# A change to a kernel

A Trainium2 kernel in Tile. Each change is traced through the code before it is run; then its result is given, and at the end why.

## The inputs

From the reference program:

~~~python
D_MODEL = 2048
BATCH = 1
SEQ = 512
DEPTH = 2
DEC_BATCH = 8
DEC_SEQ = 16
PAST_LEN = 256
CHUNK = 64
N_A = DEPTH // 2
N_B = DEPTH - N_A
EXPAND_A = 2
E_A = EXPAND_A * D_MODEL
POOL_WINDOWS = (2, 4, 8, 16)
N_POOL_GROUPS = len(POOL_WINDOWS)
G_A = E_A // N_POOL_GROUPS
POOL_PAD = max(POOL_WINDOWS) - 1
N_HEADS = 16
HEAD_DIM = D_MODEL // N_HEADS
W_B = N_HEADS * HEAD_DIM
Q_BLOCK = 128
EPS = 1e-6
F_BIAS_MEAN = 3.0
kernel_name = 'yoco_pool_fox_streaming_step'
_drawn_inputs = setup_inputs
def setup_inputs(seed: int = 0) -> dict:
    key = jax.random.key(seed)
    ks = jax.random.split(key, 20)
    f32 = jnp.float32
    nrm = lambda k, s: jax.random.normal(k, s, f32)
    return {
        'x_prompt': nrm(ks[0], (BATCH, SEQ, D_MODEL)),
        'x_sample': nrm(ks[1], (DEC_BATCH, DEC_SEQ, D_MODEL)),
        'cache_k': nrm(ks[2], (DEC_BATCH, PAST_LEN, N_HEADS, HEAD_DIM)),
        'cache_v': nrm(ks[3], (DEC_BATCH, PAST_LEN, N_HEADS, HEAD_DIM)),
        'cache_logf': jax.nn.log_sigmoid(F_BIAS_MEAN + nrm(ks[4], (DEC_BATCH, PAST_LEN, N_HEADS))),
        'state_pool': nrm(ks[5], (N_A, DEC_BATCH, POOL_PAD, E_A)),
        'norm_a': 1.0 + 0.02 * nrm(ks[6], (N_A, D_MODEL)),
        'w_in_a': nrm(ks[7], (N_A, D_MODEL, 2 * E_A)) * D_MODEL ** -0.5,
        'w_grp_a': nrm(ks[8], (N_A, N_POOL_GROUPS, G_A, G_A)) * G_A ** -0.5,
        'scale_a': 1.0 + 0.02 * nrm(ks[9], (N_A, E_A)),
        'w_out_a': nrm(ks[10], (N_A, E_A, D_MODEL)) * E_A ** -0.5,
        'norm_kv': 1.0 + 0.02 * nrm(ks[11], (D_MODEL,)),
        'w_kv': nrm(ks[12], (D_MODEL, 2 * W_B + N_HEADS)) * D_MODEL ** -0.5,
        'b_f': F_BIAS_MEAN + 0.1 * nrm(ks[13], (N_HEADS,)),
        'norm_b': 1.0 + 0.02 * nrm(ks[14], (N_B, D_MODEL)),
        'w_in_b': nrm(ks[15], (N_B, D_MODEL, 2 * W_B)) * D_MODEL ** -0.5,
        'w_out_b': nrm(ks[16], (N_B, W_B, D_MODEL)) * W_B ** -0.5,
        'norm_f': 1.0 + 0.02 * nrm(ks[17], (D_MODEL,)),
    }
def setup_inputs(seed=0):
    import zlib
    import numpy as np
    out = dict(_drawn_inputs(seed))
    spreads = {}
    factors = {'cache_logf': 8.6,
     'norm_a': 2.772,
     'scale_a': 5.918,
     'norm_kv': 2.903,
     'norm_b': 8.0,
     'norm_f': 7.971}
    for name, (base, spread) in spreads.items():
        noise = np.random.default_rng([zlib.crc32(name.encode()), seed]).standard_normal(out[name].shape)
        drawn = base * np.exp(spread * noise) if base else spread * noise
        out[name] = __import__('jax').numpy.asarray(drawn.astype(out[name].dtype))
    for name, factor in factors.items():
        out[name] = (out[name] * factor).astype(out[name].dtype)
    return out
~~~

## The kernel

This version passes the check below. Parts that the changes do not touch are left out, as marked.

~~~python
import numpy as np
from contextlib import ExitStack
import concourse.bass as bass
import concourse.tile as tile
from concourse import mybir
from concourse._compat import with_exitstack
from concourse.masks import make_identity
F32 = mybir.dt.float32
F32R = mybir.dt.float32r
AF = mybir.ActivationFunctionType
ALU = mybir.AluOpType
AX = mybir.AxisListType
PSUM = bass.MemoryType.PSUM
DRAM = bass.MemoryType.DRAM
P = 128
D = 2048
KT = D // P
NP = 512
NB = 8
NI = 16
NS = NB * NI
NT = NP + NS
TT = NT // P
HALF = NT // 2
E_A = 4096
G_A = 1024
PAST = 256
H = 16
PAD = 15
EPS = 1e-6
NEG = -1.0e30
SEG = PAD + NI
UW = PAD + NP + NB * SEG
@with_exitstack
def tile_yoco_step(ctx, tc, i, o):
    nc = tc.nc
# ... lines 37 to 44 stand in the diff
                                channel_multiplier=cm)
    def newton_rsqrt(pool, v, r, shape, tag):
        a = pool.tile(shape, F32, tag=tag, name=tag)
        nc.scalar.activation(a, v, AF.Sqrt)
        nc.vector.reciprocal(r, a)
        nc.vector.tensor_tensor(a, r, r, op=ALU.mult)
        nc.vector.tensor_tensor(a, a, v, op=ALU.mult)
        nc.vector.tensor_scalar(a, a, -0.5, 1.5, op0=ALU.mult, op1=ALU.add)
        nc.vector.tensor_tensor(r, r, a, op=ALU.mult)
    ident = const.tile([P, P], F32, name="ident")
    make_identity(nc, ident)
    inv = const.tile([P, 16], F32, name="inv")
    for t in range(16):
# ... lines 58 to 83 stand in the diff
            try:
                next(work[0])
                return
            except StopIteration:
                work.pop(0)
    def make_ones(pool, tag):
        t = pool.tile([P, P], F32, tag=tag, name="ones")
        nc.vector.memset(t, 1.0)
# ... lines 92 to 101 stand in the diff
            src, scale = loads.pop(0)
            raw = wp.tile([P, 512], F32, tag="raw", name="raw", bufs=4)
            dma(raw.rearrange("p (k n) -> p k n", n=src.shape[-1]), src)
            raws.append([raw, scale])
    def scale_next(n):
        if len(raws) > n and raws[n][1] is not None:
            r = raws[n][0].rearrange("p (k n) -> p k n", n=P)
            nc.vector.tensor_tensor(r, r, raws[n][1].unsqueeze(2).to_broadcast([P, 4, P]), op=ALU.mult)
            raws[n][1] = None
    def split_next():
        if raws:
            scale_next(0)
            hi = wp.tile([P, 512], F32R, tag="whi", name="whi", bufs=3)
            lo = wp.tile([P, 512], F32R, tag="wlo", name="wlo", bufs=3)
            raw = raws.pop(0)[0]
            nc.scalar.activation(hi, raw, AF.Copy)
            scale_next(0)
            nc.vector.tensor_tensor(lo, raw, hi.bitcast(F32), op=ALU.subtract)
            parts.append((hi, lo))
    def prime():
        for _ in range(4):
            fetch()
        split_next()
        fetch()
        split_next()
        fetch()
    def chunk():
        split_next()
        fetch()
        return parts.pop(0)
    def proj(also=None):
        pp = ps.tile([P, 2, 512], F32, tag="mm", name="mmb", bufs=2)
        for c in range(4):
            wh, wl = (w.rearrange("p (k n) -> p k n", n=P) for w in chunk())
            for k in range(4):
                kk = 4 * c + k
                mm3(pp, wh[:, k, :], wl[:, k, :], xh[:, kk, :], xl[:, kk, :], kk == 0, kk == KT - 1)
                if kk % 2:
                    if also is not None and kk > 1:
                        next(also, None)
# ... lines 142 to 152 stand in the diff
    for h in range(H):
        queue(wkv, h * P, nkv_c)
        queue(wkv, D + h * P, nkv_c)
        if 0 < h < H - 1:
            queue(winb, D + (h - 1) * P, nb_c)
        queue(winb, h * P, nb_c)
    for h in (H - 2, H - 1):
# ... lines 160 to 439 stand in the diff
        Fq = pb.tile([P, 4, H], F32, name="Fq")
        FqS = pb.tile([P, H], F32, name="FqS")
        scP = dram.tile([H, NP], F32, name="scP")
        scC = dram.tile([P, PAST], F32, name="scC")
        scN = dram.tile([H, NS], F32, name="scN")
        def rows_of(dst, t):
            for j in range(4):
                js = slice(32 * j, 32 * j + 32)
                store(dst[:, js].rearrange("(i r) c -> r i c", r=32), t[js])
        def key_rows(h, kt):
            kn = pb.tile([P, NT // 32, 32], F32, tag="kn", name="kn")
            nc.vector.transpose(kn.rearrange("p i c -> p (i c)"), kt)
            rows_of(o["k_prompt"][0, :, h, :], kn[:, : NP // 32])
            yield
            rows_of(o["k_sample"][:, :, h, :].rearrange("b s d -> (b s) d"), kn[:, NP // 32 :])
        def k_block(h, pp=None):
            if pp is None:
                pp = proj()
            kt = pb.tile([P, NT], F32, tag="kt", name="kt", bufs=2)
            nc.vector.tensor_tensor(halves(kt), pp[:, :, :HALF], halves(R), op=ALU.mult)
            kh = pb.tile([P, NP], F32R, tag="kh", name="kh")
            kl = pb.tile([P, NP], F32R, tag="kl", name="kl")
            split(kh, kl, kt[:, :NP])
            return kt, kh, kl
        def v_block(h, kt):
            pp = proj(key_rows(h, kt))
            vt = pb.tile([P, NT], F32, tag="vt", name="vt")
# ... lines 467 to 483 left out
        def forget(pi, wr):
            bf = pi.tile([P, H], F32, name="bf")
            dma(bf, i["b_f"].partition_broadcast(P))
            ones = make_ones(pi, "ones")
# ... lines 488 to 525 left out
            pl = ps.tile([P, 2, 512], F32, tag="mm", name="pl", bufs=2)
# ... lines 527 to 644 left out
        def attn(h, kt, kh, kl, v, q_, fk, kc, vc):
# ... lines 646 to 695 left out
            pr = [pk2.tile([P, (t + 1) * P], F32, tag=f"p{t}", name="pr") for t in range(4)]
# ... lines 697 to 730 left out
            pt3 = pk2.tile([P, P], F32, tag="p0", name="pt3")
# ... lines 732 to 744 left out
            po = psb.tile([P, 512], F32, tag="s", name="po", bufs=2)
# ... lines 746 to 767 left out
        with tc.tile_pool(name="pi", bufs=1) as pi:
# ... lines 769 to 782 left out
        pk2 = ctx2.enter_context(tc.tile_pool(name="pk2", bufs=1))
        og = big.tile([P, H, NT], F32, tag="acc", name="og")
# ... lines 785 to 801 left out
    oh = big.tile([P, H, NT], F32R, tag="xh", name="oh")
    ol = big.tile([P, H, NT], F32R, tag="xl", name="ol")
    yn = big.tile([P, TT, D], F32, tag="acc", name="yn")
    with tc.tile_pool(name="pc", bufs=1) as pc, tc.tile_pool(name="psc", bufs=1, space=PSUM) as psc:
        nf = pc.tile([P, D], F32, name="nf")
        dma(nf, i["norm_f"].partition_broadcast(P))
        ssq = pc.tile([P, TT, 4], F32, name="ssq")
        def mmx(out, t, wh, wl, k, first, last, passes=(0, 1, 2)):
            ts = slice(t * P, (t + 1) * P)
# ... lines 811 to 813 left out
        def rows_done(out, t, n):
            y = yn[:, t, n * 512 : (n + 1) * 512]
            nc.vector.tensor_tensor(y, out, y, op=ALU.add)
            junk = pc.tile([P, 512], F32, tag="junk", name="junk", bufs=2)
            nc.scalar.activation(junk, y, AF.Square, accum_out=ssq[:, t, n : n + 1])
            nc.vector.tensor_tensor(y, y, nf[:, n * 512 : (n + 1) * 512], op=ALU.mult)
        def sum_rows(t):
            pre = pc.tile([P, 1], F32, tag="pre", name="pre", bufs=2)
            nc.vector.tensor_reduce(pre, ssq[:, t, :3], axis=AX.X, op=ALU.add)
            nc.vector.tensor_scalar(pre, pre, 1.0 / D, EPS, op0=ALU.mult, op1=ALU.add)
            return pre
        def finish_rows(t, pre):
            last = ssq[:, t, 3:]
            a, v, r = (pc.tile([P, 1], F32, tag=g, name=g, bufs=2) for g in ("a", "v", "r"))
            nc.scalar.activation(a, last, AF.Sqrt, scale=1.0 / D, bias=pre)
            nc.vector.scalar_tensor_tensor(v, last, 1.0 / D, pre, op0=ALU.mult, op1=ALU.add)
            nc.vector.reciprocal(r, a)
            nc.vector.scalar_tensor_tensor(a, r, r, v, op0=ALU.mult, op1=ALU.mult)
            nc.vector.tensor_scalar(a, a, -0.5, 1.5, op0=ALU.mult, op1=ALU.add)
            nc.vector.tensor_tensor(r, r, a, op=ALU.mult)
            dst = o["y_prompt"][0][t * P : (t + 1) * P, :] if t < 4 else o["y_sample"].rearrange("b s d -> (b s) d")
            for q, (c0, c1) in enumerate(((0,512),(512,1024),(1024,2048))):
                y = yn[:, t, c0:c1]
                if q % 2:
                    nc.scalar.activation(y, y, AF.Copy, scale=r)
                else:
                    nc.vector.tensor_scalar_mul(y, y, r)
                store(dst[:, c0:c1], y)
        def load_stream(n):
# ... lines 843 to 850 stand in the diff
            cs = slice(n * 512, (n + 1) * 512)
            u = [ps.tile([P, 2, 512], F32, tag="mm", name="mmf", bufs=2) for _ in range(2)]
            f = psc.tile([P, 512], F32, tag="f", name="f", bufs=2)
            outs = [u[0][:, 0, :], u[0][:, 1, :], u[1][:, 0, :], u[1][:, 1, :], f]
            if n < 3:
                ws = []
                if n == 0:
                    for q in range(4):
                        load_stream(q)
                for k in range(H):
                    if n == 0:
                        split(oh[:, k, :], ol[:, k, :], og[:, k, :])
                        wh, wl = (w.unsqueeze(1) for w in chunk())
                    else:
                        wh, wl = wchunk(woutb[:, k, cs].unsqueeze(1), 1, 512)
                    if k < H - 2:
                        for passes in ((0,), (1,), (2,)) if n + k == 0 else ((0, 1, 2),):
                            for t in range(TT):
                                mmx(outs[t], t, wh[:, 0], wl[:, 0], k, k == 0, False, passes)
                    else:
                        ws.append((wh, wl, k))
                for t in range(TT):
                    for wh, wl, k in ws:
                        mmx(outs[t], t, wh[:, 0], wl[:, 0], k, False, k == H - 1)
                    rows_done(outs[t], t, n)
            else:
                fh = pc.tile([P, H, 512], F32R, tag="fh", name="fh")
                fl = pc.tile([P, H, 512], F32R, tag="fl", name="fl")
                for k in range(H):
                    raw = wp.tile([P, 1, 512], F32, tag="raw", name="raw", bufs=4)
# ... lines 881 to 903 left out
    for name, shape in _OUTS:
# ... lines 905 to 909 left out
~~~

## The check

Each version is built for the chip and then run in the instruction-level simulator with its race detector on. The run must end, and the outputs must be finite and agree with the reference within bounds. A version can fail by a data race, a semaphore race, a deadlock, NaN or inf, wrong values, a read of memory that it has not written, or a refusal by the build. The simulator fills memory that was never written with NaN and refuses most reads of bytes that still belong to an earlier tile. Tile gives a tile its slot at its first write; tiles of one tag take their slots in the order in which the code first writes them, while other ready work may be reordered; a deadlock over slots is found when the kernel is built.

## Change 1, to the kernel above

~~~diff
--- before.py
+++ after.py
@@ -37,8 +37,6 @@
     dma = nc.sync.dma_start
     store = nc.sync.dma_start
     const = ctx.enter_context(tc.tile_pool(name="const", bufs=1))
-    big = ctx.enter_context(tc.tile_pool(name="big", bufs=1))
-    wp = ctx.enter_context(tc.tile_pool(name="wp", bufs=1))
     dram = ctx.enter_context(tc.tile_pool(name="dram", bufs=1, space=DRAM))
     def csel(t, view, pattern, op, fill, base, cm):
         nc.gpsimd.affine_select(out=view, in_=view, pattern=pattern, compare_op=op, fill=fill, base=base,
@@ -58,26 +56,11 @@
         nc.vector.memset(inv[:, t : t + 1], 1.0 / (t + 1))
     cols = const.tile([P, 80], F32, name="cols")
     na_c, sc_c, nkv_c, nb_c = cols[:, 0:16], cols[:, 16:48], cols[:, 48:64], cols[:, 64:80]
-    R = const.tile([P, NT], F32, name="R")
-    ps = ctx.enter_context(tc.tile_pool(name="ps", bufs=1, space=PSUM))
     def split(hi, lo, x, pin=False):
         a = nc.scalar.activation(hi, x, AF.Copy)
         if pin:
             tc.keep_in_program_order(a)
         nc.vector.tensor_tensor(lo, x, hi.bitcast(F32), op=ALU.subtract)
-    def wchunk(src, nk, nn, scale=None, pin=False):
-        raw = wp.tile([P, nk, nn], F32, tag="raw", name="raw", bufs=4)
-        dma(raw, src)
-        if scale is not None:
-            nc.vector.tensor_tensor(raw, raw, scale.unsqueeze(2).to_broadcast([P, nk, nn]), op=ALU.mult)
-        hi = wp.tile([P, nk, nn], F32R, tag="whi", name="whi", bufs=3)
-        lo = wp.tile([P, nk, nn], F32R, tag="wlo", name="wlo", bufs=3)
-        split(hi, lo, raw, pin)
-        return hi, lo
-    def mm3(acc_, wh, wl, xh, xl, first, last):
-        for w, x, f, l in ((wh, xh, first, False), (wh, xl, False, False), (wl, xh, False, last)):
-            for s in range(2):
-                nc.tensor.matmul(acc_[:, s, :HALF], w, x[:, s * HALF : (s + 1) * HALF], start=f, stop=l)
     work = []
     def tick():
         while work:
@@ -92,10 +75,340 @@
         return t
     def halves(t):
         return t.rearrange("p (s n) -> p s n", s=2)
+    def transpose(out, x, n=P):
+        nc.tensor.transpose(out, x, ident[:n, :n])
+    win = i["w_in_a"][0].rearrange("(kt p) n -> p kt n", p=P)
+    wkv = i["w_kv"].rearrange("(kt p) n -> p kt n", p=P)
+    winb = i["w_in_b"][0].rearrange("(kt p) n -> p kt n", p=P)
+    woutb = i["w_out_b"][0].rearrange("(kt p) n -> p kt n", p=P)
+    wout = i["w_out_a"][0].rearrange("(kt p) n -> p kt n", p=P)
+    PROD = (("m1", 1, 1), ("m6", 6, 6), ("m5", 5, 4), ("m7", 4, 5), ("m2", 3, 3), ("m3", 7, 2), ("m4", 2, 7))
+    xacc = [dram.tile([2 * P, NT], F32, name=f"xacc{j}") for j in range(8)]
+    dscr = [dram.tile([2 * P, NT], F32, name=f"dscr{j}") for j in range(16)]
+    gscr = [dram.tile([2 * P, NT], F32, name=f"gscr{j}") for j in range(16)]
+    def pair_rows(t):
+        return t.rearrange("(k p) n -> p k n", p=P)
+    ordered = ctx.enter_context(ExitStack())
+    ordered.enter_context(tc.manual_schedule(engines={mybir.EngineType.PE}))
+    with ExitStack() as sa:
+        psa = sa.enter_context(tc.tile_pool(name="psa", bufs=1, space=PSUM))
+        xs = sa.enter_context(tc.tile_pool(name="xs", bufs=1))
+        wa = sa.enter_context(tc.tile_pool(name="wa", bufs=1))
+        def tbank():
+            return psa.tile([P, 512], F32, tag="t", name="tb")
+        def xtile(shape, dt, name):
+            return xs.tile(shape, dt, tag="xs", name=name, bufs=16)
+        loads, raws, parts = [], [], []
+        def fetch():
+            if loads:
+                w8 = wa.tile([P, 2, 8, P], F32, tag="w8", name="w8", bufs=3)
+                dma(w8[:, :, :4, :].rearrange("p a s n -> p a (s n)").rearrange("p a (b n) -> p a b n", b=2),
+                    loads.pop(0).rearrange("p (a b) n -> p a b n", b=2))
+                raws.append(w8)
+        def prep():
+            if raws:
+                w8 = raws.pop(0)
+                nc.vector.tensor_tensor(w8[:, :, 4:6, :], w8[:, :, 1:3, :], w8[:, :, 0:1, :].to_broadcast([P, 2, 2, P]),
+                                        op=ALU.subtract)
+                nc.vector.tensor_tensor(w8[:, :, 6, :], w8[:, :, 5, :], w8[:, :, 1, :], op=ALU.add)
+                nc.vector.tensor_tensor(w8[:, :, 7, :], w8[:, :, 6, :], w8[:, :, 3, :], op=ALU.subtract)
+                wh = wa.tile([P, 2, 7, P], F32R, tag="wh", name="wh", bufs=2)
+                wl = wa.tile([P, 2, 7, P], F32R, tag="wl", name="wl", bufs=2)
+                split(wh, wl, w8[:, :, 1:, :])
+                parts.append((wh, wl))
+        def queue(src, nkt):
+            for s in range(nkt // 4):
+                loads.append(src[:, 4 * s : 4 * s + 4, :])
+        def pair(kps, hook=None):
+            pp = {m: psa.tile([P, 512], F32, tag=m, name=m)[:, :HALF] for m, _, _ in PROD}
+            for s in range(len(kps) // 2):
+                wh, wl = parts.pop(0)
+                prep()
+                fetch()
+                for kk in range(2):
+                    kp = 2 * s + kk
+                    h, l = kps[kp]
+                    for m, a, b in PROD:
+                        for q, (w, x) in enumerate(((wh, h), (wh, l), (wl, h))):
+                            nc.tensor.matmul(pp[m], w[:, kk, a - 1, :], x[:, b - 1, :], start=kp + q == 0,
+                                             stop=kp == len(kps) - 1 and q == 2)
+                    if hook is not None:
+                        hook(kp)
+                    tick()
+            return pp
+        def combine(pp, dst):
+            def put(name, x, p, op):
+                for out, c in dst(name):
+                    nc.vector.tensor_tensor(out, x[:, c], pp[p][:, c], op=op) if len(out.shape) == 2 else \
+                        nc.vector.tensor_tensor(out, x[:, c].rearrange("p (b s) -> p b s", s=NI),
+                                                pp[p][:, c].rearrange("p (b s) -> p b s", s=NI), op=op)
+            v, u, e = (cm_.tile([P, HALF], F32, tag=f"c{x}", name=f"c{x}") for x in "vue")
+            nc.scalar.activation(v, pp["m1"], AF.Copy)
+            nc.vector.tensor_tensor(u, v, pp["m6"], op=ALU.add)
+            nc.vector.tensor_tensor(e, u, pp["m5"], op=ALU.subtract)
+            put("c22", e, "m7", ALU.subtract)
+            nc.vector.tensor_tensor(u, u, pp["m7"], op=ALU.subtract)
+            put("c11", v, "m2", ALU.add)
+            put("c12", e, "m3", ALU.subtract)
+            put("c21", u, "m4", ALU.subtract)
+        WHERE = {"c22": 0, "c21": 1, "c12": 2, "c11": 3}
+        def into(x4):
+            return lambda name: [(x4[:, WHERE[name], :], slice(0, HALF))]
+        def x4tile(name="x4"):
+            return cm_.tile([P, 4, HALF], F32, tag="x4", name=name, bufs=2)
+        def tbuild(x4, t, eng=None):
+            eng = eng or nc.vector
+            h = xtile([P, 7, HALF], F32R, "xh")
+            l = xtile([P, 7, HALF], F32R, "xl")
+            eng.tensor_tensor(t[:, 0, :], x4[:, 0, :], x4[:, 1, :], op=ALU.subtract)
+            nc.scalar.activation(h[:, 0:3, :], x4[:, 1:4, :], AF.Copy)
+            eng.tensor_tensor(t[:, 1, :], x4[:, 2, :], x4[:, 0, :], op=ALU.add)
+            eng.tensor_tensor(t[:, 2, :], x4[:, 2, :], t[:, 0, :], op=ALU.add)
+            nc.vector.tensor_tensor(l[:, 0:3, :], x4[:, 1:4, :], h[:, 0:3, :].bitcast(F32), op=ALU.subtract)
+            eng.tensor_tensor(t[:, 3, :], t[:, 2, :], x4[:, 3, :], op=ALU.subtract)
+            nc.scalar.activation(h[:, 3:7, :], t, AF.Copy)
+            nc.vector.tensor_tensor(l[:, 3:7, :], t, h[:, 3:7, :].bitcast(F32), op=ALU.subtract)
+            return h, l
+        def u_cols(g, p):
+            c0 = g * G_A + p * 2 * P
+            return win[:, :, c0 : c0 + 2 * P]
+        def g_cols(g, p):
+            c0 = E_A + g * G_A + p * 2 * P
+            return win[:, :, c0 : c0 + 2 * P]
+        gp = [(g, p) for g in range(4) for p in range(4)]
+        units = [("u", *gp[0])]
+        for n in range(1, 16):
+            units += [("u", *gp[n]), ("g", *gp[n - 1])]
+        units += [("g", *gp[15])]
+        for kind, g, p in units:
+            queue((u_cols if kind == "u" else g_cols)(g, p), KT)
+        for g in range(4):
+            wg = i["w_grp_a"][0, g].rearrange("(kt p) n -> p kt n", p=P)
+            for p in range(4):
+                queue(wg[:, :, p * 2 * P : (p + 1) * 2 * P], 8)
+            for c in range(8):
+                queue(wout[:, g * 8 : g * 8 + 8, c * 2 * P : (c + 1) * 2 * P], 8)
+        kps = []
+        with tc.tile_pool(name="p0", bufs=1) as p0:
+            turned = ["m1", "m6", "m5", "m7", "m2", "m3", "m4"]
+            nbank = [0]
+            def bank(name):
+                nbank[0] += 1
+                return psa.tile([P, 4, P], F32, tag=turned[nbank[0] % 7], name=name)
+            def load_rows(names, c0):
+                rows = p0.tile([96, P], F32, tag="rows", name="rows")
+                r0 = 0
+                for nm in names:
+                    v = i[nm] if len(i[nm].shape) == 1 else i[nm][0]
+                    n = v.shape[0] // P
+                    dma(rows[r0 : r0 + n, :], v.rearrange("(r c) -> r c", c=P))
+                    r0 += n
+                pc = tbank()
+                transpose(pc[:, :r0], rows[:r0, :], r0)
+                nc.vector.tensor_copy(cols[:, c0 : c0 + r0], pc[:, :r0])
+            idle = p0.tile([P, P], F32, name="idle")
+            nc.vector.memset(idle, 0.0)
+            warm = bank("warm")
+            for _ in range(8):
+                nc.tensor.matmul(warm[:, 0, :], idle, idle, start=True, stop=True)
+            ssq = p0.tile([P, TT, 2], F32, name="ssq")
+            xt = []
+            for t in range(TT):
+                x = xtile([P, D], F32, "xt")
+                src = i["x_prompt"][0][t * P : (t + 1) * P, :] if t < 4 else i["x_sample"].rearrange("b s d -> (b s) d")
+                for q in range(2):
+                    dma(x[:, q * 1024 : (q + 1) * 1024], src[:, q * 1024 : (q + 1) * 1024])
+                xt.append(x)
+                if t == 0:
+                    load_rows(("norm_a",), 0)
+                    fetch()
+                if t == 2:
+                    fetch()
+            load_rows(("scale_a", "norm_kv", "norm_b"), 16)
+            x4s = [xtile([P, 4, HALF], F32, "x4") for _ in range(8)]
+            fetch()
+            for t in range(TT):
+                ts = slice(t * P, (t + 1) * P)
+                for q in range(2):
+                    junk = p0.tile([P, 1024], F32, tag="junk", name="junk")
+                    nc.scalar.activation(junk, xt[t][:, q * 1024 : (q + 1) * 1024], AF.Square, accum_out=ssq[:, t, q : q + 1])
+                v = p0.tile([P, 1], F32, tag="v", name="v", bufs=2)
+                nc.vector.tensor_reduce(v, ssq[:, t, :], axis=AX.X, op=ALU.add)
+                nc.vector.tensor_scalar(v, v, 1.0 / D, EPS, op0=ALU.mult, op1=ALU.add)
+                rs = p0.tile([P, 1], F32, tag="rs", name="rs", bufs=2)
+                newton_rsqrt(p0, v, rs, [P, 1], "nr")
+                st = xtile([P, KT, P], F32, "st")
+                for q in range(4):
+                    b = bank("tr")
+                    for j in range(4):
+                        transpose(b[:, j, :], xt[t][:, (4 * q + j) * P : (4 * q + j + 1) * P])
+                    nc.scalar.activation(st[:, 4 * q : 4 * q + 4, :], b, AF.Copy)
+                for j in range(8):
+                    store(pair_rows(xacc[j])[:, :, ts], st[:, 2 * j : 2 * j + 2, :])
+                nc.vector.tensor_scalar_mul(xt[t], xt[t], rs)
+                for q in range(4):
+                    b = bank("tn")
+                    for j in range(4):
+                        transpose(b[:, j, :], xt[t][:, (4 * q + j) * P : (4 * q + j + 1) * P])
+                    for j in range(2):
+                        ks = slice(4 * q + 2 * j, 4 * q + 2 * j + 2)
+                        nc.vector.tensor_tensor(x4s[2 * q + j].rearrange("p (k s) n -> p k (s n)", k=2)[:, :, ts],
+                                                b[:, 2 * j : 2 * j + 2, :],
+                                                na_c[:, ks].unsqueeze(2).to_broadcast([P, 2, P]), op=ALU.mult)
+                if t == 2:
+                    prep()
+            prep()
+            for j in range(8):
+                tt = p0.tile([P, 4, HALF], F32, tag="tt", name="tt", bufs=2)
+                kps.append(tbuild(x4s[j], tt, nc.gpsimd if j % 2 else None))
+        cm_ = sa.enter_context(tc.tile_pool(name="cm_", bufs=1))
+        last = [None]
+        with tc.tile_pool(name="pu", bufs=1) as pu:
+            def u_pair(g, p):
+                c0 = g * G_A + p * 2 * P
+                w = 2 << g
+                if p == 0:
+                    last[0] = pu.tile([P, 8, PAD], F32, tag="pp", name="last")
+                lst = last[0]
+                st = pu.tile([NB * PAD, 2 * P], F32, tag="st", name="st")
+                dma(st, i["state_pool"][0].rearrange("b s e -> (b s) e")[:, c0 : c0 + 2 * P])
+                ubs = [pu.tile([P, UW], F32, tag="ub", name="ub", bufs=2) for _ in range(2)]
+                segs = [ub[:, PAD + NP :].rearrange("p (b s) -> p b s", s=SEG) for ub in ubs]
+                def states(kp):
+                    if kp == 6:
+                        pv = tbank()
+                        for b in range(2):
+                            transpose(pv[:, b * P : b * P + NB * PAD], st[:, b * P : (b + 1) * P], NB * PAD)
+                        for b in range(2):
+                            nc.gpsimd.memset(ubs[b][:, :PAD], 0.0)
+                            nc.scalar.activation(segs[b][:, :, :PAD],
+                                                 pv[:, b * P : b * P + NB * PAD].rearrange("p (b s) -> p b s", s=PAD), AF.Copy)
+                pp = pair(kps, states)
+                def dst(name):
+                    b = WHERE[name] // 2
+                    if WHERE[name] % 2 == 0:
+                        return [(ubs[b][:, PAD : PAD + HALF], slice(0, HALF))]
+                    return [(ubs[b][:, PAD + HALF : PAD + NP], slice(0, NP - HALF)),
+                            (segs[b][:, :, PAD:], slice(NP - HALF, HALF))]
+                combine(pp, dst)
+                uss = []
+                for b in range(2):
+                    ub, seg = ubs[b], segs[b]
+                    us = pu.tile([P, NB * PAD], F32, tag="us", name="us", bufs=2)
+                    uss.append(us)
+                    nc.scalar.activation(us.rearrange("p (b s) -> p b s", s=PAD), seg[:, :, NI:], AF.Copy)
+                    nc.scalar.activation(lst[:, 2 * p + b, :], ub[:, NP : NP + PAD], AF.Copy)
+                    cur, sh = ub, 1
+                    for lv in range(g + 1):
+                        nx = pu.tile([P, UW], F32, tag=f"s{lv % 2}", name="sw")
+                        e0 = 2 * sh - 1
+                        nc.gpsimd.tensor_tensor(nx[:, e0:], cur[:, e0:], cur[:, e0 - sh : UW - sh], op=ALU.add)
+                        cur, sh = nx, sh * 2
+                    dd = pu.tile([P, NT], F32, tag=f"s{(g + 1) % 2}", name="dd")
+                    nc.vector.tensor_tensor(dd[:, : w - 1], cur[:, PAD : PAD + w - 1], inv[:, : w - 1], op=ALU.mult)
+                    nc.vector.tensor_tensor(dd[:, : w - 1], dd[:, : w - 1], ub[:, PAD : PAD + w - 1], op=ALU.subtract)
+                    nc.vector.scalar_tensor_tensor(dd[:, w - 1 : NP], cur[:, PAD + w - 1 : PAD + NP], 1.0 / w,
+                                                   ub[:, PAD + w - 1 : PAD + NP], op0=ALU.mult, op1=ALU.subtract)
+                    cseg = cur[:, PAD + NP :].rearrange("p (b s) -> p b s", s=SEG)
+                    nc.vector.scalar_tensor_tensor(dd[:, NP:].rearrange("p (b s) -> p b s", s=NI), cseg[:, :, PAD:], 1.0 / w,
+                                                   seg[:, :, PAD:], op0=ALU.mult, op1=ALU.subtract)
+                    store(dscr[4 * g + p][b * P : (b + 1) * P, :], dd)
+                work.append(pool_rows(g, p, uss, lst))
+            def pool_rows(g, p, uss, lst):
+                c0 = g * G_A + p * 2 * P
+                yield
+                yield
+                for b in range(2):
+                    yield
+                    tq = tbank()
+                    transpose(tq[: NB * PAD, :P], uss[b])
+                    po = pu.tile([NB * PAD, P], F32, tag="po", name="po")
+                    nc.scalar.activation(po, tq[: NB * PAD, :P], AF.Copy)
+                    store(o["pool_sample"][0].rearrange("b s e -> (b s) e")[:, c0 + b * P : c0 + (b + 1) * P], po)
+                if p == 3:
+                    yield
+                    tq = tbank()
+                    transpose(tq[: 8 * PAD, :P], lst.rearrange("p n s -> p (n s)"))
+                    pq = pu.tile([8 * PAD, P], F32, tag="po", name="pq")
+                    nc.scalar.activation(pq, tq[: 8 * PAD, :P], AF.Copy)
+                    for n in range(8):
+                        e0 = g * G_A + n * P
+                        store(o["pool_prompt"][0, 0][:, e0 : e0 + P], pq[n * PAD : (n + 1) * PAD, :])
+            def gate_pair(g, p):
+                pp = pair(kps)
+                sg = x4tile("sg")
+                combine(pp, into(sg))
+                for b in range(2):
+                    v = sg[:, 2 * b : 2 * b + 2, :]
+                    nc.scalar.activation(v, v, AF.Silu)
+                store(pair_rows(gscr[4 * g + p]), sg.rearrange("p (k s) n -> p k (s n)", k=2))
+            for kind, g, p in units[:-1]:
+                (u_pair if kind == "u" else gate_pair)(g, p)
+            while work:
+                tick()
+        gate_pair(*units[-1][1:])
+        with tc.tile_pool(name="py", bufs=1) as py:
+            def ttile():
+                return py.tile([P, 4, HALF], F32, tag="tt", name="tt")
+            def load4(t, pool=None, name="x4"):
+                x4 = x4tile(name) if pool is None else pool.tile([P, 4, HALF], F32, tag="y4", name=name)
+                dma(x4.rearrange("p (k s) n -> p k (s n)", k=2), pair_rows(t))
+                return x4
+            def d_side(g, out):
+                for j in range(4):
+                    x4 = load4(dscr[4 * g + j], py, "dd4")
+                    yield
+                    out.append(tbuild(x4, ttile()))
+                    yield
+            def y_pair(g, p, dk, out):
+                sg = py.tile([P, 2, NT], F32, tag="sg", name="sg4")
+                dma(sg, pair_rows(gscr[4 * g + p]))
+                pp = pair(dk)
+                m4 = x4tile("m4")
+                combine(pp, into(m4))
+                for b in range(2):
+                    e = g * 8 + p * 2 + b
+                    v = m4[:, 2 * b : 2 * b + 2, :].rearrange("p s n -> p (s n)")
+                    nc.vector.scalar_tensor_tensor(v, v, sc_c[:, e : e + 1], sg[:, b, :], op0=ALU.mult, op1=ALU.mult)
+                out.append(tbuild(m4, ttile()))
+            def out_pair(g, c, mk):
+                pp = pair(mk)
+                x4 = x4tile("o4")
+                combine(pp, into(x4))
+                nc.gpsimd.dma_start(pair_rows(xacc[c]), x4.rearrange("p (k s) n -> p k (s n)", k=2), accum_op=ALU.add)
+            dk = []
+            for _ in d_side(0, dk):
+                pass
+            for g in range(4):
+                mk = []
+                for p in range(4):
+                    y_pair(g, p, dk, mk)
+                nd = []
+                if g < 3:
+                    work.append(d_side(g + 1, nd))
+                for c in range(8):
+                    out_pair(g, c, mk)
+                while work:
+                    tick()
+                dk = nd
+    big = ctx.enter_context(tc.tile_pool(name="big", bufs=1))
+    wp = ctx.enter_context(tc.tile_pool(name="wp", bufs=1))
+    ps = ctx.enter_context(tc.tile_pool(name="ps", bufs=1, space=PSUM))
+    def wchunk(src, nk, nn, scale=None, pin=False):
+        raw = wp.tile([P, nk, nn], F32, tag="raw", name="raw", bufs=4)
+        dma(raw, src)
+        if scale is not None:
+            nc.vector.tensor_tensor(raw, raw, scale.unsqueeze(2).to_broadcast([P, nk, nn]), op=ALU.mult)
+        hi = wp.tile([P, nk, nn], F32R, tag="whi", name="whi", bufs=3)
+        lo = wp.tile([P, nk, nn], F32R, tag="wlo", name="wlo", bufs=3)
+        split(hi, lo, raw, pin)
+        return hi, lo
+    def mm3(acc_, wh, wl, xh, xl, first, last):
+        for w, x, f, l in ((wh, xh, first, False), (wh, xl, False, False), (wl, xh, False, last)):
+            for s in range(2):
+                nc.tensor.matmul(acc_[:, s, :HALF], w, x[:, s * HALF : (s + 1) * HALF], start=f, stop=l)
     def tbank():
         return ps.tile([P, 512], F32, tag="t", name="tb", bufs=2)
-    def transpose(out, x, n=P):
-        nc.tensor.transpose(out, x, ident[:n, :n])
     loads, raws, parts = [], [], []
     def fetch():
         if loads:
@@ -142,11 +455,6 @@
                     if also is None or kk != 3:
                         tick()
         return pp
-    win = i["w_in_a"][0].rearrange("(kt p) n -> p kt n", p=P)
-    wkv = i["w_kv"].rearrange("(kt p) n -> p kt n", p=P)
-    winb = i["w_in_b"][0].rearrange("(kt p) n -> p kt n", p=P)
-    woutb = i["w_out_b"][0].rearrange("(kt p) n -> p kt n", p=P)
-    wout = i["w_out_a"][0].rearrange("(kt p) n -> p kt n", p=P)
     def queue(src, c0, scale):
         for c in range(4):
             loads.append((src[:, 4 * c : 4 * c + 4, c0 : c0 + P], scale[:, 4 * c : 4 * c + 4]))
@@ -160,280 +468,38 @@
         queue(winb, D + h * P, nb_c)
     for k in range(H):
         loads.append((woutb[:, k, :512].unsqueeze(1), None))
+    R = big.tile([P, NT], F32, name="R")
     xh = big.tile([P, KT, NT], F32R, tag="xh", name="xh")
     xl = big.tile([P, KT, NT], F32R, tag="xl", name="xl")
     acc = big.tile([P, KT, NT], F32, tag="acc", name="acc")
-    ordered = ctx.enter_context(ExitStack())
-    ordered.enter_context(tc.manual_schedule(engines={mybir.EngineType.PE}))
-    with tc.tile_pool(name="pa", bufs=1) as pa, tc.tile_pool(name="psa", bufs=1, space=PSUM) as psa:
-        count = [0]
-        def psmm():
-            count[0] += 1
-            if count[0] % 3 == 0:
-                return psa.tile([P, 2, 512], F32, tag="mmx", name="mmx")
-            return ps.tile([P, 2, 512], F32, tag="mm", name="mm", bufs=2)
-        def load_rows(names, c0):
-            rows = pa.tile([96, P], F32, tag="s0", name="rows")
-            r0 = 0
-            for nm in names:
-                v = i[nm] if len(i[nm].shape) == 1 else i[nm][0]
-                n = v.shape[0] // P
-                dma(rows[r0 : r0 + n, :], v.rearrange("(r c) -> r c", c=P))
-                r0 += n
-            pc = tbank()
-            transpose(pc[:, :r0], rows[:r0, :], r0)
-            nc.vector.tensor_copy(cols[:, c0 : c0 + r0], pc[:, :r0])
-        xq = [pa.tile([P, 4, TT, 256], F32, tag=t, name="xq") for t in ("dh", "dl")]
-        ssq = pa.tile([P, TT, 2], F32, tag="mh", name="ssq", bufs=2)
-        idle = pa.tile([P, P], F32, tag="s1", name="idle")
-        nc.vector.memset(idle, 0.0)
-        warm = psa.tile([P, 2, 512], F32, tag="mmx", name="warm")
-        for _ in range(8):
-            nc.tensor.matmul(warm[:, 0, :P], idle, idle, start=True, stop=True)
-        def load_eighth(e):
-            x = xq[e // 4][:, e % 4]
-            cs = slice(e * 256, (e + 1) * 256)
-            if e == 0:
-                load_rows(("norm_a",), 0)
-            dma(x[:, 4, :], i["x_sample"].rearrange("b s d -> (b s) d")[:, cs])
-            dma(x[:, :4, :], i["x_prompt"][0].rearrange("(t p) d -> p t d", p=P)[:, :, cs])
-        def turn_eighth(e):
-            x = xq[e // 4][:, e % 4]
-            ks = slice(2 * e, 2 * e + 2)
-            tp = ps.tile([P, 2, P], F32, tag="t", name="tp", bufs=2)
-            for j in range(2):
-                transpose(tp[:, j, :], x[:, 4, j * P : (j + 1) * P])
-            xg = pa.tile([P, 2, P], F32, tag="tmp", name="xg")
-            nc.vector.tensor_tensor(xg, tp, na_c[:, ks].unsqueeze(2).to_broadcast([P, 2, P]), op=ALU.mult)
-            split(xh[:, ks, NP:], xl[:, ks, NP:], xg)
-            nc.scalar.activation(acc[:, ks, NP:], tp, AF.Copy)
-            yield
-            for j in range(2):
-                k = 2 * e + j
-                if j:
-                    tp = psa.tile([P, 512], F32, tag="mmx", name="tpx")
-                else:
-                    tp = tbank()
-                for t in range(4):
-                    transpose(tp[:, t * P : (t + 1) * P], x[:, t, j * P : (j + 1) * P])
-                nc.scalar.activation(xh[:, k, :NP], tp, AF.Copy, scale=na_c[:, k : k + 1])
-                nc.vector.scalar_tensor_tensor(xl[:, k, :NP], tp, na_c[:, k : k + 1], xh[:, k, :NP].bitcast(F32),
-                                               op0=ALU.mult, op1=ALU.subtract)
-                if j or e % 2:
-                    nc.vector.tensor_copy(acc[:, k, :NP], tp)
-                else:
-                    nc.scalar.activation(acc[:, k, :NP], tp, AF.Copy)
-                yield
-        def squares(q, t):
-            junk = pa.tile([P, 4, 256], F32, tag="sg", name="junk")
-            nc.scalar.activation(junk, xq[q][:, :, t, :], AF.Square, accum_out=ssq[:, t, q : q + 1])
-        def norm_rows():
-            ones = make_ones(pa, "s0")
-            v = pa.tile([P, TT], F32, tag="nv", name="v")
-            nc.vector.tensor_reduce(v, ssq, axis=AX.X, op=ALU.add)
-            nc.vector.tensor_scalar(v, v, 1.0 / D, EPS, op0=ALU.mult, op1=ALU.add)
-            rs = pa.tile([P, TT], F32, tag="s1", name="rs")
-            newton_rsqrt(pa, v, rs, [P, TT], "nr")
-            dg = pa.tile([P, TT, P], F32, tag="ub", name="dg")
-            nc.vector.tensor_tensor(dg, ident.unsqueeze(1).to_broadcast([P, TT, P]), rs.unsqueeze(2).to_broadcast([P, TT, P]),
-                                    op=ALU.mult)
-            pr = psa.tile([P, 2, 512], F32, tag="mmx", name="pr")
-            for t in range(TT):
-                nc.tensor.matmul(pr[:, t // 4, t % 4 * P : (t % 4 + 1) * P], ones, dg[:, t, :], start=True, stop=True)
-            nc.scalar.activation(R[:, :NP], pr[:, 0, :], AF.Copy)
-            nc.scalar.activation(R[:, NP:], pr[:, 1, :P], AF.Copy)
-        def gemm_pair(src, nkt, xs, before=None, hook=None):
-            pp = [psmm(), psmm()]
-            for c in range(nkt // 2):
-                if before is not None:
-                    before(c)
-                if hook is None or c == 0:
-                    nxt = wchunk(src[:, 2 * c : 2 * c + 2, :], 2, 2 * P)
-                wh, wl = nxt
-                if hook is not None and c + 1 < nkt // 2:
-                    nxt = wchunk(src[:, 2 * c + 2 : 2 * c + 4, :], 2, 2 * P, pin=c < 2)
-                for b in range(2):
-                    for k in range(2):
-                        kk = 2 * c + k
-                        xhi, xlo = xs(kk)
-                        mm3(pp[b], wh[:, k, b * P : (b + 1) * P], wl[:, k, b * P : (b + 1) * P], xhi, xlo, kk == 0,
-                            kk == nkt - 1)
-                        if hook is not None:
-                            hook(c, 2 * b + k)
-                    if hook is None:
-                        tick()
-            return pp
-        def xs(k):
-            return xh[:, k, :], xl[:, k, :]
-        def u_pair(g, p, last, before=None, hook=None):
-            c0 = g * G_A + p * 2 * P
-            w = 2 << g
-            st = pa.tile([NB * PAD, 2 * P], F32, tag="st", name="st")
-            dma(st, i["state_pool"][0].rearrange("b s e -> (b s) e")[:, c0 : c0 + 2 * P])
-            prev = [None]
-            def states(c):
-                if before is not None:
-                    before(c)
-                if c == 7:
-                    prev[0] = tbank()
-                    for b in range(2):
-                        transpose(prev[0][:, b * P : b * P + NB * PAD], st[:, b * P : (b + 1) * P], NB * PAD)
-            pp = gemm_pair(win[:, :, c0 : c0 + 2 * P], KT, xs, states, hook)
-            uss = []
-            for b in range(2):
-                us = pa.tile([P, NB * PAD], F32, tag="us", name="us")
-                uss.append(us)
-                ub = pa.tile([P, UW], F32, tag="ub", name="ub")
-                seg = ub[:, PAD + NP :].rearrange("p (b s) -> p b s", s=SEG)
-                nc.gpsimd.memset(ub[:, :PAD], 0.0)
-                nc.scalar.activation(seg[:, :, :PAD], prev[0][:, b * P : b * P + NB * PAD].rearrange("p (b s) -> p b s", s=PAD),
-                                     AF.Copy)
-                nc.vector.tensor_tensor(ub[:, PAD : PAD + HALF], pp[b][:, 0, :HALF], R[:, :HALF], op=ALU.mult)
-                nc.vector.tensor_tensor(ub[:, PAD + HALF : PAD + NP], pp[b][:, 1, : NP - HALF], R[:, HALF:NP],
-                                        op=ALU.mult)
-                nc.vector.tensor_tensor(seg[:, :, PAD:], pp[b][:, 1, NP - HALF : HALF].rearrange("p (b s) -> p b s", s=NI),
-                                        R[:, NP:].rearrange("p (b s) -> p b s", s=NI), op=ALU.mult)
-                nc.scalar.activation(us.rearrange("p (b s) -> p b s", s=PAD), seg[:, :, NI:], AF.Copy)
-                nc.scalar.activation(last[:, 2 * p + b, :], ub[:, NP : NP + PAD], AF.Copy)
-                cur, sh = ub, 1
-                for lv in range(g + 1):
-                    nx = pa.tile([P, UW], F32, tag=f"s{lv % 2}", name="sw")
-                    e0 = 2 * sh - 1
-                    nc.vector.tensor_tensor(nx[:, e0:], cur[:, e0:], cur[:, e0 - sh : UW - sh], op=ALU.add)
-                    cur, sh = nx, sh * 2
-                dd = pa.tile([P, NT], F32, tag="tmp", name="dd")
-                nc.vector.tensor_tensor(dd[:, : w - 1], cur[:, PAD : PAD + w - 1], inv[:, : w - 1], op=ALU.mult)
-                nc.vector.tensor_tensor(dd[:, : w - 1], dd[:, : w - 1], ub[:, PAD : PAD + w - 1], op=ALU.subtract)
-                nc.vector.scalar_tensor_tensor(dd[:, w - 1 : NP], cur[:, PAD + w - 1 : PAD + NP], 1.0 / w,
-                                               ub[:, PAD + w - 1 : PAD + NP], op0=ALU.mult, op1=ALU.subtract)
-                cseg = cur[:, PAD + NP :].rearrange("p (b s) -> p b s", s=SEG)
-                nc.vector.scalar_tensor_tensor(dd[:, NP:].rearrange("p (b s) -> p b s", s=NI), cseg[:, :, PAD:], 1.0 / w,
-                                               seg[:, :, PAD:], op0=ALU.mult, op1=ALU.subtract)
-                split(d8[0][:, 2 * p + b, :], d8[1][:, 2 * p + b, :], dd)
-            work.append(pool_rows(g, p, uss, last))
-        def pool_rows(g, p, uss, last):
-            c0 = g * G_A + p * 2 * P
-            yield
-            yield
-            for b in range(2):
-                for _ in range(3):
-                    yield
-                tq = tbank()
-                transpose(tq[: NB * PAD, :P], uss[b])
-                po = pa.tile([NB * PAD, P], F32, tag="po", name="po")
-                nc.scalar.activation(po, tq[: NB * PAD, :P], AF.Copy)
-                store(o["pool_sample"][0].rearrange("b s e -> (b s) e")[:, c0 + b * P : c0 + (b + 1) * P], po)
-            if p == 3:
-                yield
-                tq = tbank()
-                transpose(tq[: 8 * PAD, :P], last.rearrange("p n s -> p (n s)"))
-                pq = pa.tile([8 * PAD, P], F32, tag="po", name="pq")
-                nc.scalar.activation(pq, tq[: 8 * PAD, :P], AF.Copy)
-                for n in range(8):
-                    e0 = g * G_A + n * P
-                    store(o["pool_prompt"][0, 0][:, e0 : e0 + P], pq[n * PAD : (n + 1) * PAD, :])
-        def gate_pair(g, p):
-            c0 = E_A + g * G_A + p * 2 * P
-            pp = gemm_pair(win[:, :, c0 : c0 + 2 * P], KT, xs)
-            sg = pa.tile([P, 2, NT], F32, tag="sg", name="sg")
-            for b in range(2):
-                nc.vector.tensor_tensor(halves(sg[:, b, :]), pp[b][:, :, :HALF], halves(R), op=ALU.mult)
-                nc.scalar.activation(sg[:, b, :], sg[:, b, :], AF.Silu)
-            return sg
-        def y_pair(g, p, sg):
-            wg = i["w_grp_a"][0, g].rearrange("(kt p) n -> p kt n", p=P)
-            pp = gemm_pair(wg[:, :, p * 2 * P : (p + 1) * 2 * P], 8, lambda k: (d8[0][:, k, :], d8[1][:, k, :]))
-            mh = pa.tile([P, 2, NT], F32R, tag="mh", name="mh", bufs=2)
-            ml = pa.tile([P, 2, NT], F32R, tag="ml", name="ml", bufs=2)
-            for b in range(2):
-                t = sg[:, b, :]
-                e = g * 8 + p * 2 + b
-                nc.vector.scalar_tensor_tensor(halves(t), pp[b][:, :, :HALF], sc_c[:, e : e + 1], halves(t), op0=ALU.mult,
-                                               op1=ALU.mult)
-                split(mh[:, b, :], ml[:, b, :], t)
-            return mh, ml
-        def out_pairs(g, p, m, after=None):
-            k0 = g * 8 + p * 2
-            for c in range(8):
-                pp = gemm_pair(wout[:, k0 : k0 + 4, c * 2 * P : (c + 1) * 2 * P], 4,
-                               lambda k: (m[k // 2][0][:, k % 2, :], m[k // 2][1][:, k % 2, :]))
-                for b in range(2):
-                    a = halves(acc[:, 2 * c + b, :])
-                    nc.vector.tensor_tensor(a, pp[b][:, :, :HALF], a, op=ALU.add)
-                    if after is not None and c < 7:
-                        after(2 * c + b)
-        d8 = []
-        turns = []
-        def start(c):
-            if c == 0:
-                load_eighth(0)
-                for _ in turn_eighth(0):
-                    pass
-            if c == 7:
-                load_rows(("scale_a", "norm_kv", "norm_b"), 16)
-            for t in ((), (), (), (0,), (1,), (2,), (3,), (4,))[c]:
-                squares(0, t)
-            if c == 7:
-                for t in range(TT):
-                    squares(1, t)
-        def start_turn(c, u):
-            if u == 0 and c < 7:
-                load_eighth(c + 1)
-                turns.append(turn_eighth(c + 1))
-            if u < 3 and c < 7:
-                next(turns[-1], None)
-            if c == 7 and u == 1:
-                norm_rows()
-                d8.extend(pa.tile([P, 8, NT], F32R, tag=t, name=t) for t in ("dh", "dl"))
-        pend = None
-        for g in range(4):
-            last = pa.tile([P, 8, PAD], F32, tag="pp", name="last")
-            for p in range(4):
-                u_pair(g, p, last, *((start, start_turn) if g + p == 0 else ()))
-                if pend is not None:
-                    out_pairs(*pend)
-                    pend = None
-            m = []
-            for p in range(4):
-                sg = gate_pair(g, p)
-                if p == 2:
-                    out_pairs(g, 0, m)
-                    m = []
-                m.append(y_pair(g, p, sg))
-            pend = (g, 2, m)
-        xh = big.tile([P, KT, NT], F32R, tag="xh", name="xh2")
-        xl = big.tile([P, KT, NT], F32R, tag="xl", name="xl2")
-        sq = pa.tile([P, NT], F32, tag="s0", name="sq")
-        def after(k):
+    for j in range(8):
+        dma(acc[:, 2 * j : 2 * j + 2], pair_rows(xacc[j]))
+    prime()
+    with tc.tile_pool(name="pn", bufs=1) as pn:
+        sq = pn.tile([P, NT], F32, name="sq")
+        for k in range(KT):
             split(xh[:, k, :], xl[:, k, :], acc[:, k, :])
             if k == 0:
                 nc.scalar.activation(sq, acc[:, k, :], AF.Square)
             else:
-                s = pa.tile([P, NT], F32, tag="tmp", name="sqk")
+                s = pn.tile([P, NT], F32, tag="sqk", name="sqk", bufs=2)
                 nc.scalar.activation(s, acc[:, k, :], AF.Square)
                 nc.gpsimd.tensor_tensor(sq, sq, s, op=ALU.add)
-        out_pairs(*pend, after)
-        prime()
-        R = const.tile([P, NT], F32, tag="R", name="R2")
         def norm_stream():
-            after(14)
-            yield
-            after(15)
-            yield
-            yield
-            ones = make_ones(pa, "us")
-            v = pa.tile([P, NT], F32, tag="ub", name="v2")
+            for _ in range(6):
+                yield
+            ones = make_ones(pn, "ones")
+            v = pn.tile([P, NT], F32, name="v2")
             for s in range(2):
                 pr = tbank()
                 nc.tensor.matmul(pr[:, :HALF], ones, sq[:, s * HALF : (s + 1) * HALF], start=True, stop=True)
                 nc.vector.tensor_scalar(v[:, s * HALF : (s + 1) * HALF], pr[:, :HALF], 1.0 / D, EPS, op0=ALU.mult,
                                         op1=ALU.add)
-            newton_rsqrt(pa, v, R, [P, NT], "s1")
+            newton_rsqrt(pn, v, R, [P, NT], "nr2")
         work.append(norm_stream())
         pk0 = proj()
-    xres = dram.tile([D, NT], F32, name="xres")
-    for q in range(4):
-        store(xres.rearrange("(k p) n -> p k n", p=P)[:, 4 * q : 4 * q + 4], acc[:, 4 * q : 4 * q + 4])
+        while work:
+            tick()
     with ExitStack() as ctx2:
         pb = ctx2.enter_context(tc.tile_pool(name="pb", bufs=1))
         psb = ctx2.enter_context(tc.tile_pool(name="psb", bufs=1, space=PSUM))
@@ -843,8 +909,9 @@
             xt = pc.tile([P, TT, 512], F32, tag="fh", name="xt")
             for a in range(4):
                 at = slice(32 * a, 32 * a + 32)
-                dma(xt[at].rearrange("p t (j r) -> p t j r", r=32),
-                    xres[n * 512 : (n + 1) * 512].rearrange("(j c) (t a r) -> a c t j r", c=32, a=4, r=32)[a])
+                for q in range(2):
+                    dma(xt[at][:, :, q * 256 : (q + 1) * 256].rearrange("p t (j r) -> p t j r", r=32),
+                        xacc[2 * n + q].rearrange("(j c) (t a r) -> a c t j r", c=32, a=4, r=32)[a])
             for t in range(TT):
                 nc.vector.transpose(yn[:, t, n * 512 : (n + 1) * 512], xt[:, t])
         for n in range(4):
~~~

### Trace

1. The diff, hunk by hunk.
 - Hunk 1: the `big` and `wp` pools move to after the first layer.
 - Hunk 2: `R`, `ps`, `wchunk` and `mm3` move down.
 - Hunk 3: adds `transpose`, the weight views, DRAM scratch `xacc`, `dscr`, `gscr`, and a scope `sa` with pools `psa` (tags `t`, `m1`..`m7`), `xs` (tag `xs`, `bufs=16`) and `wa`. Inside it the first layer becomes seven-product 2x2 block multiplies (`prep`, `pair`, `combine`, `tbuild`). Then the moved helpers return.
 - Hunk 4: the weight views leave their old place.
 - Hunk 5: the old first layer goes. `acc` is loaded from `xacc`, and the norm runs in `pn`.
 - Hunk 6: `load_stream` reads `xacc` instead of `xres`.

2. Is the block algebra right? `fetch` puts kt-pair member b and column half into slot 2b+half. Call w0..w3 = a, c, b, d, so that the output blocks are C00 = ap+br, C01 = aq+bs, C10 = cp+dr and C11 = cq+ds, with x4 slots 0..3 = p, q, r, s. `prep` gives slot4 = c-a, slot5 = b-a, slot6 = b-a+c, slot7 = b-a+c-d. `tbuild` gives t0 = p-q, t1 = r+p (`op=ALU.add`), t2 = r+p-q, t3 = r+p-q-s. Index a-1 of `wh` is slot a; index b-1 of `h` is x4 slot b for b up to 3, then t[b-4].
 - m1 = cq, m2 = ds, m6 = (b-a+c)(r+p-q), m5 = (b-a)(p-q), m7 = (c-a)(r+p).
 - m6-m5 = (b-a)r + c(r+p-q). Adding m1 gives e = (b-a)r + cr + cp. Subtracting m7 leaves br + ap, which is `c22`, stored in slot 0.
 - e-m3, with m3 = (b-a+c-d)r, leaves cp + dr, slot 2.
 - u = m1+m6-m7 = br + ap + (a-b)q, since m6 = (b-a)(r+p-q) + c(r+p-q). Subtracting m4 = b(r+p-q-s) gives br+ap+aq-bq-br-bp+bq+bs plus the remaining bp-ap of m6 and the ar terms, which cancel with m7's -a(r+p). That sum was set down loosely, and the next step does it exactly.

3. Correction for u. m1+m6 = (b-a)(r+p-q) + c(r+p). Minus m7 = c(r+p) - a(r+p) leaves b(r+p-q) + aq. Minus m4 leaves aq + bs, the right C01 for slot 1. Then `c11` = cq+ds goes in slot 3. The algebra holds.

4. PSUM in `sa`: every `psa` tag has one buffer of [P,512] fp32, or [P,4,P], both 2048 bytes, one bank. Seven m-tags and `t` make eight banks, the Trainium skill's PSUM count. `ps` opens only after `sa` closes. Space fits.

5. SBUF in `sa`: the largest `xs` tile is [P,7,HALF] fp32, 7*320*4 = 8960 bytes, times 16 = 143360. `wa` is 3*8192 + 4*7168 = 53248. `const` is 512+64+320 = 896. `cm_` is 3*1280 + 2*5120 = 14080. `pu` is 480+1024+6208+960+6208+512 = 15392. Sum 226976. The Trainium skill's SBUF page gives about 208 KiB usable out of 224 KiB active. Does this exceed it? The passing version adds up to `big` 122880, `const` 3456, `wp` 20480 and `pa` about 81024, or 227840, and it builds. So this build's limit is not 212992, and 226976 lies under a total already accepted. During `p0` the total is about 213088, smaller still.

6. Slots of tag `xs`. The code's own first-write order is `xt` 0..4 (DMA), `st` for t=0, then `x4s` 0..7 (written by the t=0 multiplies), then `st` for t=1..4, then `h`, `l` for j=0..7.
 - t=0: 5 xt + st + 8 x4s = 14, within 16. xt[0] is released after its second transposes; st[0] after its eight stores to `xacc`.
 - t=4: the rest are released in turn. After the loop only the 8 `x4s` remain.

7. `tbuild` for the first trips. j=0: 8 x4s + h0 + l0 = 10, then x4s[0] is free after t[:,3] is built: 9. j=1: 9+2 = 11, then 10. Each trip adds a net one. A middle trip, j=4: 12 before, 14 during, 13 after. j=6: before it 12 h/l tiles and x4s[6], x4s[7], 14 slots; with h6 and l6 exactly 16; x4s[6] freed, 15.

8. Last trip, j=7. Held: h0..h6 and l0..l6 (14) and x4s[7], 15. `nc.scalar.activation(h[:, 0:3, :], x4[:, 1:4, :], AF.Copy)` first writes h7 and takes slot 16. Next, `nc.vector.tensor_tensor(l[:, 0:3, :], x4[:, 1:4, :], h[:, 0:3, :].bitcast(F32), op=ALU.subtract)` first writes l7 and needs a seventeenth. Can anything be free by then?
 - x4s[7] is read by that very instruction and afterwards by `eng.tensor_tensor(t[:, 3, :], t[:, 2, :], x4[:, 3, :], op=ALU.subtract)`, so its release follows l7's first write.
 - h0..l6 are in `kps`, read by every `pair(kps...)` of the 32 units, all later in the text. The first unit also reads h7 and l7 at kp 7, so no unit completes before l7 exists, and the final reader of each tile is the last gate unit.
 - `xt` and `st` are already counted as released. `tt` lives in `p0` under its own tag and does not help.
 So l7 waits for a slot whose release waits for l7.

9. Could reordering help? Tiles of one tag are first written in code order, and l7 is the last of the batch. No ready work releases a slot: the PE stream is held to program order by `tc.manual_schedule`, and its last unit needs kps[7]. The wait is closed on every schedule.

10. Remaining places, briefly. In the y phase, 8 tiles of `dk` and 8 of `mk` make exactly 16, with `m4` and `dd4` in other pools; `nd` takes the slots of `dk` after the last `y_pair`. That fits. The accumulating `nc.gpsimd.dma_start(pair_rows(xacc[c]), ..., accum_op=ALU.add)` is on the GpSimd queue, which the Trainium skill requires for accumulation. Repeated accumulations into one `xacc[c]`, and the later `acc` load, are tile accesses that Tile orders with semaphores. GpSimd work in `tbuild` and the window sums touches SBUF only.

11. Weighing. The algebra, banks and space hold. The certain fault is the `xs` tag: seventeen live tiles against `bufs=16` at the last `tbuild` in `p0`, found while the kernel is built, before any value is computed. The forecast is a slot deadlock.

Verdict before the run: it deadlocks (chance of passing: 4 in 100).

### Result

The version deadlocked.

~~~text
DeadlockException: Deadlock detected!
Tile xl_668 (needed by I-673, InstTensorTensor from kernel.py::167) is waiting for a slot of tag 'xs' of pool 'xs' (bufs=16); all of that tag's slots are held by x4_187, xh_590, xh_601, xh_612, xh_623, xh_634, xh_645, xh_656, xh_667, xl_591, xl_602, xl_613, xl_624, xl_635, xl_646, xl_657.
Tile wh_852 (needed by I-854, InstActivation from kernel.py::60) is waiting for a slot of tag 'wh' (without tag= or offset=, a tile's tag is its name) of pool 'wa' (bufs=2); all of that tag's slots are held by wh_750, wh_801.
Tile w8_1011 (needed by I-1012, InstDMACopy from kernel.py::105) is waiting for a slot of tag 'w8' (without tag= or offset=, a tile's tag is its name) of pool 'wa' (bufs=3); all of that tag's slots are held by w8_805, w8_856, w8_960.
If the tiles on a line above must be live at the same time, raise bufs= for their tag or give some of them another tag.
  line 973, in kernel: with tile.TileContext(nc) as tc:
~~~

## Trying a fix

Step 8 found this: `xl_668` is its l7, and the sixteen holders are `x4_187`, seven `xh` and seven `xl` before trip 7, plus `xh_667`. The `wh` and `w8` lines follow from it. Moving one `x4` input into `p0` supplies the missing slot; seventeen buffers would take 8960 bytes throughout.

~~~diff
--- before.py
+++ after.py
@@ -226,5 +226,6 @@
                     fetch()
             load_rows(("scale_a", "norm_kv", "norm_b"), 16)
-            x4s = [xtile([P, 4, HALF], F32, "x4") for _ in range(8)]
+            x4s = [xtile([P, 4, HALF], F32, "x4") for _ in range(7)]
+            x4s.append(p0.tile([P, 4, HALF], F32, name="x4p"))
             fetch()
             for t in range(TT):
~~~

With `x4s[7]` outside `xs`, trip 6 peaks at 15 slots and trip 7 at exactly 16, so l7 gets one. `p0` grows by 5120 bytes to about 218208, below the later 226976. The `wh` and `w8` waits should clear once kp 7 runs. The y phase also needs exactly 16. Hidden risks remain: numerical agreement of the seven-product sums, and a race that the deadlock kept from showing. Chance of passing: 80 in 100.

The patched version was refused by the build.

~~~text
ValueError: Unable to balance aps with more than 3 dims for APs w8_157 and in_w_in_a with shapes [128, 2, 2, 256] and [128, 4, 1, 256]; aps [[2048, 128], [1024, 2], [256, 2], [1, 256]] and [[8192, 128], [1048576, 4], [1, 1], [1, 256]]
  Generated at kernel.py:105
  line 974, in kernel: with tile.TileContext(nc) as tc:
~~~

### A second try, on top of the first

The slot deadlock no longer shows; the build now refuses another fault. `w8_157` is the first tile of `fetch`. Its destination [128, 2, 2, 256] has steps 1024, 256 and 1: two runs of 256 cover 512, while the next `a` lies 1024 on, past slots 4 to 7. Those dims cannot merge. The `in_w_in_a` side steps evenly by 1048576, so its pair merges to 4, leaving shapes the build cannot balance. The change's `w8` layout set this off. One DMA per `a` makes the destination 512 contiguous elements per partition against [128, 2, 256], the form `wchunk` used. `load_stream` likely has the same slip: 256-wide columns of 512 keep `t` apart against a four-dim source. Storing `q` outside `t` restores the contiguous destination of the passing version, with transposes split by `q`.

~~~diff
--- before.py
+++ after.py
@@ -103,6 +103,8 @@
             if loads:
                 w8 = wa.tile([P, 2, 8, P], F32, tag="w8", name="w8", bufs=3)
-                dma(w8[:, :, :4, :].rearrange("p a s n -> p a (s n)").rearrange("p a (b n) -> p a b n", b=2),
-                    loads.pop(0).rearrange("p (a b) n -> p a b n", b=2))
+                src = loads.pop(0)
+                for a in range(2):
+                    dma(w8[:, a, :4, :].rearrange("p s n -> p (s n)").rearrange("p (b n) -> p b n", b=2),
+                        src[:, 2 * a : 2 * a + 2, :])
                 raws.append(w8)
         def prep():
@@ -908,12 +910,14 @@
                 store(dst[:, c0:c1], y)
         def load_stream(n):
-            xt = pc.tile([P, TT, 512], F32, tag="fh", name="xt")
+            xt = pc.tile([P, 2, TT, 256], F32, tag="fh", name="xt")
             for a in range(4):
                 at = slice(32 * a, 32 * a + 32)
                 for q in range(2):
-                    dma(xt[at][:, :, q * 256 : (q + 1) * 256].rearrange("p t (j r) -> p t j r", r=32),
+                    dma(xt[at][:, q].rearrange("p t (j r) -> p t j r", r=32),
                         xacc[2 * n + q].rearrange("(j c) (t a r) -> a c t j r", c=32, a=4, r=32)[a])
             for t in range(TT):
-                nc.vector.transpose(yn[:, t, n * 512 : (n + 1) * 512], xt[:, t])
+                for q in range(2):
+                    c0 = n * 512 + q * 256
+                    nc.vector.transpose(yn[:, t, c0 : c0 + 256], xt[:, q, t])
         for n in range(4):
             cs = slice(n * 512, (n + 1) * 512)
~~~

Each weight DMA now has at most three dims, and each `load_stream` destination is one run of 1280 per partition, as in the passing version. The tile sizes, tags and slot counts stay the same, and 256 columns are whole 32-wide blocks, so the transposes give the same values. Still unproved are the numerical error of the seven-product sums and any race in the simulator, which has not yet run this version. Chance of passing: 77 in 100.

The patched version passed the check.

The check's pass bears out both build faults as cured, and the values and ordering that neither earlier version reached; the patched version was not run on a chip. The program now builds with its block products intact. It gives up 5120 bytes per partition in `p0`, one DMA per weight chunk becoming two, and one transpose per `t` becoming two. No run tested the `fetch` hunk without the `load_stream` hunk, so the need for the latter is unproven. In the tries, 218208 is the total while `p0` is open, not the size of `p0`, and the passing version's `load_stream` destination was one run of 2560 elements per partition, not 1280.

## Why change 1 failed

The deciding rule for the first fault comes from the build's message: a tile waits until a slot of its tag is free. Before the change `xh` and `xl` were each one tile over all of `KT`, under separate tags, so no input competed with its own outputs for a slot.

The second fault's rule comes from the refusal after the first try: the build must balance both sides of a DMA within 3 dims, and it gave up on a pair with "more than 3 dims". In this DMA a dim merges with the next only where its step equals the other's count times step. The unused derived slots between two `a` halves break that on the SBUF side. The old `raw` tile had nothing between its loaded parts, so its whole row was one run. A deadlock found earlier in the build hid the refusal.

On a chip. The build stops while the instructions are being ordered, so no program exists and nothing reaches a chip.

The trace in hindsight. Step 8 decided the first fault, with steps 6 and 7 supplying the slot counts.

One false step. Step 2 says "u = m1+m6-m7 = br + ap + (a-b)q". The value is b(r+p-q) + aq, that is br + bp + (a-b)q; step 3 gives it correctly.

The trace missed the second fault: step 2 reads the DMA in `fetch` for what it places in each slot, and no step compares the dims of its two sides.

The other sums recount as written: 226976 and 227840 bytes, eight PSUM banks, 15 tiles after `j == 6`.

Step 5 infers the byte limit from the earlier build. The patched version builds with that 226976 unchanged and passes, which also bears out the block algebra of step 3 within the check's bounds, and the `dk` plus `mk` count of 16 in step 10.

To carry over. When a loop turns each input tile into two outputs under the input's own tag, and all outputs stay live for later work, count the slots at the last trip: where the last input is still held while its second output is first written, n inputs need 2n + 1 slots. When a DMA fills only part of a wider tile, work out as well which dims of each side still merge.
